# A change to a kernel

A Trainium2 kernel in raw Bass. Each change is traced through the code before it is run; then its result is given, and at the end why.

## The inputs

From the reference program:

~~~python
D_MODEL = 1024
BATCH = 1
SEQ = 2048
DEPTH = 1
N_MIXERS = 3
N_CONV_LAYERS = len(range(0, DEPTH, N_MIXERS))
N_NSA_LAYERS = len(range(1, DEPTH, N_MIXERS))
N_MLA_LAYERS = len(range(2, DEPTH, N_MIXERS))
EPS = 1e-6
NEG = -1e30
BIG = 1e30
ROPE_THETA = 500000.0
CONV_WIDTH = 31
NSA_HEADS = 16
NSA_KV_GROUPS = 4
NSA_HEAD_DIM = D_MODEL // NSA_HEADS
NSA_ROT_DIM = NSA_HEAD_DIM // 4
CMP_BLOCK = 32
CMP_STRIDE = 16
SLC_BLOCK = 64
SLC_TOP_N = 16
WINDOW = 512
NSA_Q_BLOCK = 64
NSA_Q_DIM = NSA_HEADS * NSA_HEAD_DIM
NSA_KV_DIM = NSA_KV_GROUPS * NSA_HEAD_DIM
NSA_SIZES = [NSA_Q_DIM] + [NSA_KV_DIM] * 6 + [3 * NSA_HEADS]
NSA_IN = sum(NSA_SIZES)
NSA_SPLITS = [int(v) for v in np.cumsum(NSA_SIZES)[:-1]]
MLA_HEADS = 16
MLA_Q_LORA = 384
MLA_KV_LORA = 256
MLA_NOPE = 64
MLA_ROPE = 32
MLA_V = 64
MLA_QK = MLA_NOPE + MLA_ROPE
MLA_IN = MLA_Q_LORA + MLA_KV_LORA + MLA_ROPE
MLA_Q_BLOCK = 128
N_EXPERTS = 16
N_GROUPS = 4
EXPERTS_PER_GROUP = N_EXPERTS // N_GROUPS
~~~

The reference program's inputs, by name, type and shape:

~~~text
x: float32 [1, 2048, 1024]
c: float32 [1, 1024]
norm_mix_g: float32 [1, 1024]
norm_ffn_g: float32 [1, 1024]
w_ada: float32 [1, 1024, 6144]
b_ada: float32 [1, 6144]
conv_w_pw1: float32 [1, 1024, 2048]
conv_b_pw1: float32 [1, 2048]
conv_w_dw: float32 [1, 31, 1024]
conv_b_dw: float32 [1, 1024]
conv_ln_g: float32 [1, 1024]
conv_ln_b: float32 [1, 1024]
conv_w_pw2: float32 [1, 1024, 1024]
conv_b_pw2: float32 [1, 1024]
nsa_w_in: float32 [0, 1024, 2608]
nsa_w_cmp1: float32 [0, 2, 32, 64, 64]
nsa_w_cmp2: float32 [0, 2, 64, 64]
nsa_cmp_pos: float32 [0, 2, 32, 64]
nsa_q_gain: float32 [0, 64]
nsa_k_gain: float32 [0, 3, 64]
nsa_w_out: float32 [0, 1024, 1024]
mla_w_in: float32 [0, 1024, 672]
mla_q_lat_g: float32 [0, 384]
mla_kv_lat_g: float32 [0, 256]
mla_w_uq: float32 [0, 384, 1536]
mla_w_ukv: float32 [0, 256, 2048]
mla_q_gain: float32 [0, 96]
mla_k_gain: float32 [0, 96]
mla_w_out: float32 [0, 1024, 1024]
router_w: float32 [1024, 16]
router_bias: float32 [16]
moe_w_in: float32 [1, 16, 1024, 1024]
moe_w_out: float32 [1, 16, 512, 1024]
~~~

## The kernel

This version passes the check below. Parts that the changes do not touch are left out, as marked.

~~~python
from contextlib import ExitStack
import concourse.bass as bass
from concourse import mybir
F32 = mybir.dt.float32
F32R = mybir.dt.float32r
F16 = mybir.dt.float16
BF16 = mybir.dt.bfloat16
I32 = mybir.dt.int32
ALU = mybir.AluOpType
ACT = mybir.ActivationFunctionType
AX_X = mybir.AxisListType.X
P = 128
EPS = 1e-6
BIG = 1e30
def kernel_program(nc, x, c, norm_mix_g, norm_ffn_g, w_ada, b_ada, conv_w_pw1, conv_b_pw1, conv_w_dw,
                   conv_b_dw, conv_ln_g, conv_ln_b, conv_w_pw2, conv_b_pw2, router_w, router_bias,
                   moe_w_in, moe_w_out, out):
    _, S, D = x.shape
    KD = D // P
    TB = 512
    NB = S // TB
    TT = TB // P
    NT = S // P
    CW = conv_w_dw.shape[1]
    HIST = CW - 1
    NP = KD // 2
    E = router_w.shape[1]
    NG = 4
    EG = E // NG
    DE = moe_w_out.shape[2]
    KE = DE // P
    MT = 2 * S // P + E - 1
    MTP = MT + 1
    H = D // 2
    NR = 4
    NPIECE = w_ada.shape[2] // H
    x1_dram = nc.dram_tensor("x1_scratch", (S, D), F32, kind="Internal").ap()
    h2_dram = nc.dram_tensor("h2_scratch", (S, D), F32, kind="Internal").ap()
    y_dram = nc.dram_tensor("y_scratch", (MT * P, D), F32, kind="Internal").ap()
    keep = ExitStack()
    with keep:
        def sem(name, ctx=keep):
            return ctx.enter_context(nc.semaphore(name))
        def sb(name, shape, dt=F32, ctx=keep):
            return ctx.enter_context(nc.sbuf_tensor(name, shape, dt))
# ... lines 46 to 48 left out
        bank = [keep.enter_context(nc.psum_tensor(f"bank{i}", [P, 512], F32)) for i in range(8)]
        conv = ExitStack()
        with conv:
            def cb(name, shape, dt=F32):
                return sb(name, shape, dt, conv)
            def cs(name):
                return sem(name, conv)
            ps_a, ps_g = [bank[0], bank[1]], [bank[2], bank[3]]
# ... lines 57 to 64 left out
            ybuf = cb("ybuf", [P, TT, D])
            xr = cb("xr", [P, 2, D])
            h2 = cb("h2", [P, 2, D])
            h2T = cb("h2T", [P, KD, P])
            sig = cb("sig", [P, 2, TB])
            sq = cb("sq", [P, 2, TB])
            rstd = cb("rstd", [P, TB])
            eps_col = cb("eps_col", [P, 1])
            junk = cb("junk", [P, 2, D], BF16)
            gb_row = cb("gb_row", [P, D])
            G2_row = cb("G2_row", [P, D])
            sh2_row = cb("sh2_row", [P, D])
            ones_mean = cb("ones_mean", [P, P])
            ones_row = cb("ones_row", [1, P])
            vec_rows = cb("vec_rows", [7 * KD, P])
            vec = cb("vec", [P, 7 * KD])
            wdw_rows = cb("wdw_rows", [CW, D])
            wdw = cb("wdw", [P, KD, CW])
            csil = cb("csil", [P, KD])
            cols = cb("cols", [P, 2 * KD])
            rw = cb("rw", [P, KD, E])
            small = cb("small", [P, 8, TT])
            half = cb("half", [P, TT])
            V_NG, V_B1, V_BDW, V_LG, V_LB, V_C = 0, KD, 3 * KD, 4 * KD, 5 * KD, 6 * KD
            ada = [v, s]
            csil_bc = xr[:, 0, :].rearrange("p (k m) -> p k m", k=KD)
            bada = [h2[:, 1, i * H:(i + 1) * H] for i in range(2)]
            sh1_row, sc1_row = ybuf[:, 0, :], ybuf[:, 1, :]
            g1_row = ybuf[:, 2, :]
            b2_row, ng2_row = ybuf[:, 3, :], h2[:, 0, :]
            mod_rows = [sh1_row, sc1_row, g1_row, sh2_row[:], G2_row[:], g2_row[:]]
            ss1, r1, ss2, r2 = (small[:, i, :] for i in range(4))
            m1, m2 = small[:, 4, :], small[:, 5, :]
            consts = cs("consts")
            ident0 = cs("ident0")
# ... lines 100 to 109 left out
            xr_in = [cs(f"xr_in{i}") for i in range(2)]
            ss1_done, rstd1_done, xn_done = cs("ss1_done"), cs("rstd1_done"), cs("xn_done")
            ms1_done, ms2_done = cs("ms1_done"), cs("ms2_done")
            t_full = [cs(f"t_full{i}") for i in range(2)]
            t_free = [cs(f"t_free{i}") for i in range(2)]
            g_full, a_full = cs("g_full"), cs("a_full")
            sig_done, glu_done = cs("sig_done"), cs("glu_done")
            tap_done, hist_done = cs("tap_done"), cs("hist_done")
            mean_full, ln1_done = cs("mean_full"), cs("ln1_done")
            sq_done, var_step = cs("sq_done"), cs("var_step")
            std_done, rstd_done, ln2_done, silu_done = cs("std_done"), cs("rstd_done"), cs("ln2_done"), cs("silu_done")
            y_full, y_free = cs("y_full"), cs("y_free")
            x1_done, ss2_done, rstd2_done = cs("x1_done"), cs("ss2_done"), cs("rstd2_done")
            h2_half, h2_done = cs("h2_half"), cs("h2_done")
            x1_out = [cs(f"x1_out{i}") for i in range(TT)]
            h2_out = [cs(f"h2_out{i}") for i in range(2)]
            def before_x(b):
                if b < 2:
                    return 4 * b, 4 * b
                return 12 * b - 16, 8 * b - 8
            def before_router(q):
                absent = 4 * max(0, q + 3 - NB)
                return 12 * q + 12 - absent, 8 * q + 12 - absent
            def tile_rows(ap, b, i):
                return ap[b * TB + i * P:b * TB + (i + 1) * P, :]
            x_rows = x.rearrange("o s d -> (o s) d")
            block = conv.enter_context(nc.Block())
            def load_x(sp, b):
                for i in range(TT):
                    sp.dma_start(xt[:, i, :], tile_rows(x_rows, b, i)).then_inc(x_in[i], 16)
            def load_w1(sp, b, p):
                for cc in range(2):
                    if b or p:
                        sp.wait_ge(a_full, KD * b + 2 * p + cc - 1)
                    ch = 2 * p + cc
                    for ag in range(2):
                        col = ag * D + ch * P
                        sp.dma_start(w1[:, cc, :, ag, :], conv_w_pw1[0, :, col:col + P].rearrange(
                            "(k p) m -> p k m", p=P)).then_inc(w1_in[cc], 16)
            def load_xr(sp, q, tiles):
                for i in tiles:
                    if i >= 2:
                        sp.wait_ge(x1_done, TT * q + i - 1)
                    else:
                        sp.wait_ge(x1_done, TT * q)
                    sp.dma_start(xr[:, i % 2, :], tile_rows(x_rows, q, i)).then_inc(xr_in[i % 2], 16)
            def sp_block(sp, b, first=False, last=False):
                for p in range(1, NP):
                    load_w1(sp, b, p)
# ... lines 159 to 168 left out
            def _(sp):
                vecs = [(norm_mix_g, V_NG, KD), (conv_b_pw1, V_B1, 2 * KD), (conv_b_dw, V_BDW, KD),
                        (conv_ln_g, V_LG, KD), (conv_ln_b, V_LB, KD), (c, V_C, KD)]
                for t, at, n in vecs:
                    sp.dma_start(vec_rows[at:at + n, :], t.rearrange("o (k p) -> (o k) p", p=P)).then_inc(vec_in, 16)
                sp.dma_start(wdw_rows[:], conv_w_dw[0]).then_inc(vec_in, 16)
                sp.dma_start(rw[:], router_w.rearrange("(k p) e -> p k e", p=P)).then_inc(vec_in, 16)
                sp.dma_start(b2_row, conv_b_pw2.to_broadcast([P, D])).then_inc(vec_in, 16)
                sp.dma_start(ng2_row, norm_ffn_g.to_broadcast([P, D])).then_inc(vec_in, 16)
                for j in range(NPIECE):
                    if j >= 2:
                        sp.wait_ge(mods_row, j - 1)
                    sp.dma_start(ada[j % 2][:], w_ada[0].rearrange("(k p) n -> p k n", p=P)[:, :, j * H:(j + 1) * H]).then_inc(ada_in[j % 2], 16)
                    sp.dma_start(bada[j % 2], b_ada[:, j * H:(j + 1) * H].to_broadcast([P, H])).then_inc(ada_in[j % 2], 16)
                    if j == 1:
                        load_x(sp, 0)
                sp.dma_start(w2[:], conv_w_pw2[0].rearrange("(k p) n -> p k n", p=P)).then_inc(w2_in, 16)
                load_w1(sp, 0, 0)
                for b in range(NB):
                    sp_block(sp, b, first=b == 0, last=b == NB - 1)
                load_xr(sp, NB - 1, range(TT))
                for i in range(TT):
                    sp.wait_ge(x1_out[i], 16 * NB)
                for i in range(2):
                    sp.wait_ge(h2_out[i], 16 * NB * TT // 2)
            def rstd_of_x(pool, b):
                pool.wait_ge(ss1_done, TT * (b + 1))
                pool.tensor_scalar(m1, ss1, 1.0 / D, EPS, ALU.mult, ALU.add).then_inc(ms1_done, 1)
                pool.wait_ge(ms1_done, b + 1)
                pool.wait_ge(xn_done, TT * b)
                pool.tensor_tensor(r1, m1, half[:], ALU.pow).then_inc(rstd1_done, 1)
            def pool_post(pool, q):
                for j in range(2):
                    for i in (2 * j, 2 * j + 1):
                        pool.wait_ge(x1_done, TT * q + i + 1)
                        pool.dma_start(tile_rows(x1_dram, q, i), ybuf[:, i, :]).then_inc(x1_out[i], 16)
                    pool.wait_ge(ss2_done, TT * q + 2 * j + 2)
                    pair = slice(2 * j, 2 * j + 2)
                    pool.tensor_scalar(m2[:, pair], ss2[:, pair], 1.0 / D, EPS, ALU.mult, ALU.add).then_inc(ms2_done, 1)
                    pool.wait_ge(ms2_done, 2 * q + j + 1)
                    pool.wait_ge(h2_half, TT * q)
                    pool.tensor_tensor(r2[:, pair], m2[:, pair], half[:, pair], ALU.pow).then_inc(rstd2_done, 1)
                    for i in (2 * j, 2 * j + 1):
                        pool.wait_ge(h2_done, TT * q + i + 1)
                        pool.dma_start(tile_rows(h2_dram, q, i), h2[:, i % 2, :]).then_inc(h2_out[i % 2], 16)
            def pool_block(pool, b, first=False, last=False):
                if not last:
                    rstd_of_x(pool, b + 1)
                if not first:
                    pool_post(pool, b - 1)
            @block.gpsimd
            def _(pool):
                pool.memset(ident[:], 0.0).then_inc(ident0, 1)
                pool.wait_ge(ident0, 1)
                pool.affine_select(out=ident[:], in_=ident[:], compare_op=ALU.not_equal, fill=1.0, base=0,
                                   pattern=[[-1, P]], channel_multiplier=1).then_inc(consts, 1)
                pool.memset(ones_mean[:], 1.0 / D).then_inc(consts, 1)
                pool.memset(ones_row[:], 1.0).then_inc(consts, 1)
                pool.memset(half[:], -0.5).then_inc(consts, 1)
                pool.memset(u[:, :, 0:HIST], 0.0).then_inc(consts, 1)
                pool.wait_ge(consts, 5)
                rstd_of_x(pool, 0)
                for b in range(NB):
                    pool_block(pool, b, first=b == 0, last=b == NB - 1)
                pool_post(pool, NB - 1)
            def transpose_x(pe, b):
                pe.wait_ge(xn_done, TT * (b + 1))
                for k in range(KD):
                    n = before_x(b)[k % 2] + k // 2
                    if n:
                        pe.wait_ge(t_free[k % 2], n)
                    for i in range(TT):
                        last = pe.transpose(ps_t[k % 2][:, i * P:(i + 1) * P], xt[:, i, k * P:(k + 1) * P], ident[:])
                    last.then_inc(t_full[k % 2], 1)
            def pointwise1(pe, b, p):
                if p == 0:
                    for t in range(2):
                        pe.wait_ge(t_free[t], before_x(b)[t] + 4)
                for cc in range(2):
                    pe.wait_ge(w1_in[cc], 32 * (NP * b + p + 1))
                    if b or p:
                        pe.wait_ge(glu_done, KD * b + 2 * p + cc - 1)
                    for ps, ag, full in ((ps_g, 1, g_full), (ps_a, 0, a_full)):
                        for k in range(KD):
                            last = pe.matmul(ps[cc][:], w1[:, cc, k, ag, :], hT[:, k, :], start=(k == 0), stop=(k == KD - 1))
                        last.then_inc(full, 1)
            def mean(pe, b, p):
                pe.wait_ge(tap_done, 2 * CW * (NP * b + p + 1))
                for cc in range(2):
                    ch = 2 * p + cc
                    last = pe.matmul(ps_m[:], ones_mean[:], v[:, ch, :], start=(ch == 0), stop=(ch == KD - 1))
                if p == NP - 1:
                    last.then_inc(mean_full, 1)
            def variance(pe, q):
                pe.wait_ge(ln1_done, KD * (q + 1))
                for k in range(KD):
                    pe.wait_ge(sq_done, KD * q + k + 1)
                    pe.matmul(ps_m[:], ones_mean[:], sq[:, k % 2, :], start=(k == 0), stop=(k == KD - 1)).then_inc(var_step, 1)
            def pointwise2(pe, q, i):
                if i == 0:
                    pe.wait_ge(silu_done, KD * (q + 1))
                for h in range(2):
                    pe.wait_ge(y_free, 2 * TT * q + 2 * i + h)
                    cols_h = slice(h * H, (h + 1) * H)
                    for k in range(KD):
                        pe.matmul(ps_y[:], s[:, k, i * P:(i + 1) * P], w2[:, k, cols_h], start=(k == 0), stop=False)
                    pe.matmul(ps_y[:], ones_row[:], gb_row[0:1, cols_h], start=False, stop=True).then_inc(y_full, 1)
            def router(pe, q, i):
                n0, n1 = before_router(q)[0] + 2 * i, before_router(q)[1] + i
                pe.wait_ge(h2_done, TT * q + i + 1)
                for t, n in ((0, n0), (1, n1)):
                    pe.wait_ge(t_free[t], n)
                    for k in range(4):
                        at = (4 * t + k) * P
                        last = pe.transpose(ps_t[t][:, k * P:(k + 1) * P], h2[:, i % 2, at:at + P], ident[:])
                    last.then_inc(t_full[t], 1)
                pe.wait_ge(t_free[0], n0 + 1)
                pe.wait_ge(t_free[1], n1 + 1)
                for k in range(KD):
                    last = pe.matmul(ps_t[0][:, 0:E], h2T[:, k, :], rw[:, k, :], start=(k == 0), stop=(k == KD - 1))
                last.then_inc(t_full[0], 1)
            def pe_block(pe, b, first=False, last=False):
                q = b - 1
                pointwise1(pe, b, 1)
                if not first:
                    variance(pe, q)
                    pe.wait_ge(std_done, b)
                mean(pe, b, 0)
                pointwise1(pe, b, 2)
                if not first:
                    pointwise2(pe, q, 0)
                mean(pe, b, 1)
                pointwise1(pe, b, 3)
                if not first:
                    pointwise2(pe, q, 1)
                    pointwise2(pe, q, 2)
                mean(pe, b, 2)
                if not first:
                    pointwise2(pe, q, 3)
                if not last:
                    transpose_x(pe, b + 1)
                    pointwise1(pe, b + 1, 0)
                mean(pe, b, 3)
                if not first:
                    for i in range(TT):
                        router(pe, q, i)
            @block.tensor
            def _(pe):
                pe.wait_ge(consts, 3)
                pe.wait_ge(vec_in, 160)
                pe.transpose(ps_t[0][:, 0:7 * KD], vec_rows[:], ident[0:7 * KD, 0:7 * KD]).then_inc(pro_t, 1)
                for k in range(KD):
                    last = pe.transpose(ps_t[1][:, k * CW:(k + 1) * CW], wdw_rows[:, k * P:(k + 1) * P], ident[0:CW, 0:CW])
                last.then_inc(pro_t, 1)
                pe.wait_ge(pro_v, 3)
                for j in range(NPIECE):
                    pe.wait_ge(ada_in[j % 2], 32 * (j // 2 + 1))
                    if j >= 2:
                        pe.wait_ge(mods_row, j - 1)
                    for k in range(KD):
                        last = pe.matmul(ps_a[j % 2][:], csil_bc[:, k, :], ada[j % 2][:, k, :], start=(k == 0), stop=(k == KD - 1))
                    last.then_inc(mods_full, 1)
                    if j == 3:
                        pe.wait_ge(mods_row, 4)
                        for r, row in enumerate((sh1_row, sc1_row)):
                            for n in range(2):
                                if n or r:
                                    pe.wait_ge(pro_v, 3 + 2 * r + n)
                                for k in range(4):
                                    at = (4 * n + k) * P
                                    last = pe.transpose(ps_g[0][:, k * P:(k + 1) * P], row[:, at:at + P], ident[:])
                                last.then_inc(pro_t, 1)
                transpose_x(pe, 0)
                pe.wait_ge(mods_row, NPIECE)
                pe.wait_ge(pro_v, 7)
                pointwise1(pe, 0, 0)
                for b in range(NB):
                    pe_block(pe, b, first=b == 0, last=b == NB - 1)
                variance(pe, NB - 1)
                for i in range(TT):
                    pointwise2(pe, NB - 1, i)
                for i in range(TT):
                    router(pe, NB - 1, i)
            def squares_of_x(act, b):
                for i in range(TT):
                    act.wait_ge(x_in[i], 16 * (b + 1))
                    act.wait_ge(ss1_done, TT * b + i)
                    act.activation(junk[:, 0, :], xt[:, i, :], ACT.Square, accum_out=ss1[:, i:i + 1]).then_inc(ss1_done, 1)
            def scale_x(act, b):
                act.wait_ge(rstd1_done, b + 1)
                for i in range(TT):
                    act.activation(xt[:, i, :], xt[:, i, :], ACT.Copy, scale=r1[:, i:i + 1]).then_inc(xn_done, 1)
# ... lines 361 to 366 left out
            def sigmoids(act, b, p):
                for cc in range(2):
                    ch = 2 * p + cc
                    act.wait_ge(g_full, KD * b + ch + 1)
                    if b or p:
                        act.wait_ge(glu_done, KD * b + ch - 1)
                    act.activation(sig[:, cc, :], ps_g[cc][:], ACT.Sigmoid,
                                   bias=vec[:, V_B1 + KD + ch:V_B1 + KD + ch + 1]).then_inc(sig_done, 1)
            def act_norm(act, q):
                for k in range(KD):
                    act.wait_ge(ln1_done, KD * q + k + 1)
                    act.wait_ge(var_step, KD * q + max(k - 1, 0))
                    act.activation(sq[:, k % 2, :], s[:, k, :], ACT.Square).then_inc(sq_done, 1)
                act.wait_ge(var_step, KD * (q + 1))
                act.wait_ge(ln2_done, KD * q)
                act.activation(rstd[:], ps_m[:], ACT.Sqrt, bias=eps_col[:]).then_inc(std_done, 1)
            def act_silu(act, q):
                for k in range(KD):
                    act.wait_ge(ln2_done, KD * q + k + 1)
                    act.activation(s[:, k, :], s[:, k, :], ACT.Silu, bias=vec[:, V_LB + k:V_LB + k + 1],
                                   scale=vec[:, V_LG + k:V_LG + k + 1]).then_inc(silu_done, 1)
            def copy_y(act, q, i):
                act.wait_ge(x1_out[i], 16 * q)
                act.wait_ge(h2_done, TT * q)
                for h in range(2):
                    act.wait_ge(y_full, 2 * TT * q + 2 * i + h + 1)
                    act.copy(ybuf[:, i, h * H:(h + 1) * H], ps_y[:]).then_inc(y_free, 1)
            def square_x1(act, q, i):
                act.wait_ge(x1_done, TT * q + i + 1)
                act.wait_ge(ms2_done, 2 * q)
                act.wait_ge(ss2_done, TT * q + i)
                act.activation(junk[:, 1, :], ybuf[:, i, :], ACT.Square, accum_out=ss2[:, i:i + 1]).then_inc(ss2_done, 1)
            def copy_router(act, q, i):
                n0, n1 = before_router(q)[0] + 2 * i, before_router(q)[1] + i
                for t, n in ((0, n0), (1, n1)):
                    act.wait_ge(t_full[t], n + 1)
                    act.copy(h2T[:, 4 * t:4 * t + 4, :].rearrange("p k m -> p (k m)"), ps_t[t][:]).then_inc(t_free[t], 1)
                act.wait_ge(t_full[0], n0 + 2)
                act.copy(logits[:, q * TT + i, :], ps_t[0][:, 0:E]).then_inc(t_free[0], 1)
            def act_block(act, b, first=False, last=False):
                q = b - 1
                if not first:
                    act_norm(act, q)
                sigmoids(act, b, 1)
                if not first:
                    act_silu(act, q)
                sigmoids(act, b, 2)
                if not first:
                    copy_y(act, q, 0)
                if not last:
                    squares_of_x(act, b + 1)
                    scale_x(act, b + 1)
                sigmoids(act, b, 3)
                if not first:
                    copy_y(act, q, 1)
                    copy_y(act, q, 2)
                    square_x1(act, q, 0)
                    square_x1(act, q, 1)
                    copy_y(act, q, 3)
                if not last:
                    copy_h(act, b + 1)
                if not first:
                    for i in range(2, TT):
                        square_x1(act, q, i)
                if not last:
                    sigmoids(act, b + 1, 0)
                if not first:
                    for i in range(TT):
                        copy_router(act, q, i)
            @block.scalar
            def _(act):
                act.wait_ge(pro_v, 1)
                act.activation(csil[:], vec[:, V_C:V_C + KD], ACT.Silu).then_inc(pro_a, 1)
                squares_of_x(act, 0)
                act.wait_ge(pro_v, 8)
                scale_x(act, 0)
                copy_h(act, 0)
                sigmoids(act, 0, 0)
                for b in range(NB):
                    act_block(act, b, first=b == 0, last=b == NB - 1)
                act_norm(act, NB - 1)
                act_silu(act, NB - 1)
                for i in range(TT):
                    copy_y(act, NB - 1, i)
                for i in range(TT):
                    square_x1(act, NB - 1, i)
                for i in range(TT):
                    copy_router(act, NB - 1, i)
            def glu(dve, b, p):
                if b:
                    dve.wait_ge(hist_done, NP * b)
                for cc in range(2):
                    ch = 2 * p + cc
                    dve.wait_ge(sig_done, KD * b + ch + 1)
                    dve.wait_ge(a_full, KD * b + ch + 1)
                    dve.scalar_tensor_tensor(out=u[:, ch, HIST:], in0=ps_a[cc][:], scalar=vec[:, V_B1 + ch:V_B1 + ch + 1],
                                             in1=sig[:, cc, :], op0=ALU.add, op1=ALU.mult).then_inc(glu_done, 1)
            def taps(dve, b, p, j0, j1):
                for j in range(j0, j1):
                    for cc in range(2):
                        ch = 2 * p + cc
                        n = 2 * CW * (NP * b + p) + 2 * j + cc
                        if j == 0:
                            dve.wait_ge(glu_done, KD * b + ch + 1)
                            dve.tensor_scalar(v[:, ch, :], u[:, ch, 0:TB], wdw[:, ch, 0:1], vec[:, V_BDW + ch:V_BDW + ch + 1],
                                              ALU.mult, ALU.add).then_inc(tap_done, 1)
                        else:
                            dve.wait_ge(tap_done, n - 1)
                            dve.scalar_tensor_tensor(out=v[:, ch, :], in0=u[:, ch, j:j + TB], scalar=wdw[:, ch, j:j + 1],
                                                     in1=v[:, ch, :], op0=ALU.mult, op1=ALU.add).then_inc(tap_done, 1)
                if j1 == CW:
                    dve.wait_ge(tap_done, 2 * CW * (NP * b + p + 1))
                    chs = slice(2 * p, 2 * p + 2)
                    dve.tensor_copy(u[:, chs, 0:HIST], u[:, chs, TB:TB + HIST]).then_inc(hist_done, 1)
            def layer_norm1(dve, q):
                dve.wait_ge(mean_full, q + 1)
                dve.wait_ge(y_full, 2 * TT * q)
                for k in range(KD):
                    dve.tensor_tensor(s[:, k, :], v[:, k, :], ps_m[:], ALU.subtract).then_inc(ln1_done, 1)
            def layer_norm2(dve, q):
                dve.wait_ge(std_done, q + 1)
                dve.reciprocal(rstd[:], rstd[:]).then_inc(rstd_done, 1)
                dve.wait_ge(rstd_done, q + 1)
                for k in range(KD):
                    dve.tensor_tensor(s[:, k, :], s[:, k, :], rstd[:], ALU.mult).then_inc(ln2_done, 1)
            def residual(dve, q, i):
                dve.wait_ge(y_free, 2 * TT * q + 2 * i + 2)
                dve.wait_ge(xr_in[i % 2], 16 * (2 * q + i // 2 + 1))
                dve.tensor_tensor(ybuf[:, i, :], ybuf[:, i, :], xr[:, i % 2, :], ALU.add).then_inc(x1_done, 1)
            def second_norm(dve, q, i):
                dve.wait_ge(rstd2_done, 2 * q + i // 2 + 1)
                dve.wait_ge(h2_out[i % 2], 16 * (2 * q + i // 2))
                if i >= 2:
                    dve.wait_ge(t_full[1], before_router(q)[1] + i - 1)
                elif q:
                    dve.wait_ge(t_full[1], before_router(q - 1)[1] + TT)
                dve.scalar_tensor_tensor(out=h2[:, i % 2, :], in0=ybuf[:, i, :], scalar=r2[:, i:i + 1], in1=G2_row[:],
                                         op0=ALU.mult, op1=ALU.mult).then_inc(h2_half, 1)
                dve.wait_ge(h2_half, TT * q + i + 1)
                dve.tensor_tensor(h2[:, i % 2, :], h2[:, i % 2, :], sh2_row[:], ALU.add).then_inc(h2_done, 1)
            def dve_block(dve, b, first=False, last=False):
                q = b - 1
                if not first:
                    layer_norm1(dve, q)
                    dve.wait_ge(ln1_done, KD * b)
                taps(dve, b, 0, 0, CW)
                if not first:
                    layer_norm2(dve, q)
                glu(dve, b, 1)
                taps(dve, b, 1, 0, CW)
                glu(dve, b, 2)
                taps(dve, b, 2, 0, CW)
                glu(dve, b, 3)
                if first:
                    taps(dve, b, 3, 0, CW)
                else:
                    residual(dve, q, 0)
                    residual(dve, q, 1)
                    taps(dve, b, 3, 0, 12)
                    second_norm(dve, q, 0)
                    second_norm(dve, q, 1)
                    taps(dve, b, 3, 12, 24)
                    residual(dve, q, 2)
                    residual(dve, q, 3)
                    taps(dve, b, 3, 24, CW)
                if not last:
                    glu(dve, b + 1, 0)
                if not first:
                    second_norm(dve, q, 2)
                    second_norm(dve, q, 3)
            @block.vector
            def _(dve):
                dve.memset(eps_col[:], EPS).then_inc(pro_a, 1)
                dve.wait_ge(pro_t, 1)
                dve.tensor_copy(vec[:], ps_t[0][:, 0:7 * KD]).then_inc(pro_v, 1)
                dve.wait_ge(pro_t, 2)
                dve.tensor_copy(wdw[:].rearrange("p k j -> p (k j)"), ps_t[1][:, 0:KD * CW]).then_inc(pro_v, 1)
                dve.wait_ge(pro_a, 2)
                dve.tensor_copy(csil_bc, csil[:].unsqueeze(2).to_broadcast([P, KD, P])).then_inc(pro_v, 1)
                for j in range(NPIECE):
                    dve.wait_ge(mods_full, j + 1)
                    dve.tensor_tensor(mod_rows[j // 2][:, (j % 2) * H:(j % 2 + 1) * H], ps_a[j % 2][:], bada[j % 2],
                                      ALU.add).then_inc(mods_row, 1)
                    if j == 3:
                        for n in range(4):
                            dve.wait_ge(pro_t, 3 + n)
                            dve.tensor_copy(cols[:, 4 * n:4 * n + 4],
                                            ps_g[0][:].rearrange("p (k m) -> p k m", k=4)[:, :, 0]).then_inc(pro_v, 1)
                        dve.wait_ge(pro_v, 7)
                        dve.scalar_tensor_tensor(out=cols[:, KD:], in0=cols[:, KD:], scalar=1.0, in1=vec[:, V_NG:V_NG + KD],
                                                 op0=ALU.add, op1=ALU.mult).then_inc(pro_v, 1)
                dve.wait_ge(mods_row, NPIECE)
                dve.wait_ge(vec_in, 160)
                dve.scalar_tensor_tensor(out=G2_row[:], in0=G2_row[:], scalar=1.0, in1=ng2_row, op0=ALU.add,
                                         op1=ALU.mult).then_inc(pro_v, 1)
                dve.tensor_tensor(gb_row[:], b2_row, g1_row, ALU.mult).then_inc(pro_v, 1)
                dve.wait_ge(w2_in, 16)
                for k in range(KD):
                    dve.tensor_tensor(w2[:, k, :], w2[:, k, :], g1_row, ALU.mult).then_inc(pro_v, 1)
                dve.wait_ge(pro_v, 10 + KD)
                dve.wait_ge(consts, 5)
                glu(dve, 0, 0)
                for b in range(NB):
                    dve_block(dve, b, first=b == 0, last=b == NB - 1)
                layer_norm1(dve, NB - 1)
                layer_norm2(dve, NB - 1)
                for i in range(TT):
                    residual(dve, NB - 1, i)
                for i in range(TT):
                    second_norm(dve, NB - 1, i)
        moe = ExitStack()
        with moe:
            def mb(name, shape, dt=F32):
                return sb(name, shape, dt, moe)
            def ms(name):
                return sem(name, moe)
            NE = NT * E
            wi = mb("wi", [P, KD, 2 * DE])
            wo = mb("wo", [P, KE, D])
            wi_h, wi_l = mb("wi_h", [P, KD, 2 * DE], F32R), mb("wi_l", [P, KD, 2 * DE], F32R)
# ... lines 587 to 664 left out
            POOL_IN, POOL_OUT = (2, 5), (2,)
            def expert_of(eng, t):
                return 0 if isinstance(t, int) and t == 0 else eng.value_load(texp_i[0:1, bass.ds(t, 1)], min_val=0, max_val=E - 1)
            def first_of_expert(eng, t):
                return eng.value_load(fresh_i[0:1, bass.ds(t, 1)], min_val=0, max_val=1)
            def wait_lo(eng, what, e, k):
                pool_k, n, sem_pool, sem_dve = ((POOL_IN, KD, wil_pool, wil_dve) if what == "in" else
                                                (POOL_OUT, KE, wol_pool, wol_dve))
                mine = [j for j in range(n) if (j in pool_k) == (k in pool_k)]
                eng.wait_ge(sem_pool if k in pool_k else sem_dve, len(mine) * e + mine.index(k) + 1)
            def make_lo(eng, what, e, on_pool):
                for k in range(KD if what == "in" else KE):
                    if (k in (POOL_IN if what == "in" else POOL_OUT)) != on_pool:
                        continue
                    if what == "in":
                        eng.wait_ge(wih_done, KD * e + k + 1)
                        if on_pool:
                            eng.sem_inc(pool_pass, 1)
                        eng.tensor_tensor(wi_l[:, k, :], wi[:, k, :], wi_h[:, k, :].bitcast(F32), ALU.subtract).then_inc(
                            wil_pool if on_pool else wil_dve, 1)
                    else:
                        eng.wait_ge(woh_done, KE * e + k + 1)
                        if on_pool:
                            eng.sem_inc(pool_pass, 1)
                        eng.tensor_tensor(wo_l[:, k, :], wo[:, k, :], wo_h[:, k, :].bitcast(F32), ALU.subtract).then_inc(
                            wol_pool if on_pool else wol_dve, 1)
            def split_lo(eng, what, t, on_pool):
                with eng.If(first_of_expert(eng, t)):
                    make_lo(eng, what, expert_of(eng, t), on_pool)
            def make_hi(act, what, e, t, first=False):
                for k in range(KD if what == "in" else KE):
                    if what == "in":
# ... lines 697 to 705 left out
            def split_hi(act, what, t):
                with act.If(first_of_expert(act, t)):
                    make_hi(act, what, expert_of(act, t), t)
            def load_x1(sp, n):
                for j in range(NR):
                    sp.wait_ge(out_done[j], 16 * n)
                    sp.dma_start(x1r[:, j, :], x1_dram[bass.ds((NR * n + j) * P, P), :]).then_inc(x1_in[j], 16)
            def expert_in(e, k):
                return moe_w_in[0, bass.ds(e, 1), k * P:(k + 1) * P, :].rearrange("o p n -> (o p) n")
            def expert_out(e, k):
                return moe_w_out[0, bass.ds(e, 1), k * P:(k + 1) * P, :].rearrange("o p n -> (o p) n")
            def load_expert(sp, e, first=False):
                for k in range(KD):
                    if not first:
# ... lines 720 to 726 left out
            def _(sp):
                sp.dma_start(rb[:], router_bias.rearrange("(o e) -> o e", o=1).to_broadcast([P, E])).then_inc(rb_in, 16)
                load_expert(sp, 0, first=True)
                with sp.Fori(1, E) as e:
                    load_expert(sp, e)
                for k in range(KE):
                    wait_lo(sp, "out", E - 1, k)
                load_x1(sp, 0)
                with sp.Fori(1, NT // NR) as n:
                    load_x1(sp, n)
                for j in range(NR):
                    sp.wait_ge(out_done[j], 16 * NT // NR)
# ... lines 739 to 809 left out
            def product(pe, ps, a_h, a_l, b_h, b_l, first, last):
                pe.matmul(ps, a_h, b_h, start=first, stop=False)
                pe.matmul(ps, a_h, b_l, start=False, stop=False)
                return pe.matmul(ps, a_l, b_h, start=False, stop=last)
# ... lines 814 to 853 left out
            def _(pe):
                pe.wait_ge(mconst, 9)
                pe.wait_ge(both_done, 1)
                flat = both[:].rearrange("p t e -> p (t e)")
                pe.matmul(ps_t0[:, 0:NE], below[:], flat, start=True, stop=True)
                pe.matmul(ps_t1[:, 0:NE], ones[:], flat, start=True, stop=True).then_inc(rank_full, 1)
                pe.matmul(ps_r[:, 0:MTP], zeros16[:], zeros16[:, 0:MTP], start=True, stop=False, skip_group_check=True)
                with pe.Fori(0, NT) as i:
                    for w in range(2):
                        pe.wait_ge(sel_done, 4 * i + 2 * w + 2)
                        pe.matmul(ps_r[:, 0:MTP], sel_row[:, w, :], sel_tile[:, w, :], start=False, stop=False,
                                  skip_group_check=True).then_inc(sel_used, 1)
                pe.matmul(ps_r[:, 0:MTP], zeros16[:], zeros16[:, 0:MTP], start=False, stop=True,
                          skip_group_check=True).then_inc(tok_full, 1)
                pe.wait_ge(lists, 1)
                transpose_rows(pe, 0, first=True)
                ffn_in(pe, 0, first=True)
                transpose_rows(pe, 1)
                pe_step(pe, 0)
                with pe.Fori(1, MT - 2) as t:
                    pe_step(pe, t)
                transpose_hidden(pe, MT - 2)
                ffn_in(pe, MT - 1)
                ffn_out(pe, MT - 2)
                transpose_hidden(pe, MT - 1)
                ffn_out(pe, MT - 1)
            def copy_rows(act, t):
                for i, ps in enumerate((ps_t0, ps_t1)):
                    act.wait_ge(xp_full[i], t + 1)
                    act.copy(xT_h[:, 4 * i:4 * i + 4, :].rearrange("p k m -> p (k m)"), ps[:]).then_inc(xh_done[i], 1)
# ... lines 884 to 887 left out
            def copy_hidden(act, t):
                act.wait_ge(hp_full, t + 1)
                act.copy(hidT_h[:].rearrange("p k m -> p (k m)"), ps_h[:]).then_inc(hh_done, 1)
# ... lines 891 to 913 left out
            def _(act):
                act.activation(scores[:], logits[:], ACT.Sigmoid).then_inc(sc_done, 1)
                make_hi(act, "in", 0, 0, first=True)
                make_hi(act, "out", 0, 0, first=True)
                act.wait_ge(lists, 1)
                copy_rows(act, 0)
                split_hi(act, "in", 1)
                act_gate(act, 0)
                copy_rows(act, 1)
                act_step(act, 0)
                with act.Fori(1, MT - 2) as t:
                    act_step(act, t)
                copy_hidden(act, MT - 2)
                act_gate(act, MT - 1)
                split_hi(act, "out", MT - 1)
                copy_out(act, MT - 2)
                copy_hidden(act, MT - 1)
                copy_out(act, MT - 1)
                weigh(act, 0)
                with act.Fori(1, NT // NR) as n:
                    weigh(act, n)
# ... lines 935 to 989 left out
                def bc_e(ap):
                    return ap.unsqueeze(2).to_broadcast([P, NT, E])
# ... lines 992 to 1081 left out
_INS = ['x', 'c', 'norm_mix_g', 'norm_ffn_g', 'w_ada', 'b_ada', 'conv_w_pw1', 'conv_b_pw1', 'conv_w_dw', 'conv_b_dw',
        'conv_ln_g', 'conv_ln_b', 'conv_w_pw2', 'conv_b_pw2', 'router_w', 'router_bias', 'moe_w_in', 'moe_w_out']
def kernel(**inputs):
# ... lines 1085 to 1090 left out
    for name in _INS:
        a = _np.ascontiguousarray(inputs[name])
        arrays[f"in_{name}_dram"] = a
        args.append(nc.dram_tensor(f"in_{name}_dram", a.shape, _mybir.dt.from_np(a.dtype), kind="ExternalInput").ap())
    shape = tuple(inputs["x"].shape)
    out = nc.dram_tensor("out_0_dram", shape, _mybir.dt.float32, kind="ExternalOutput").ap()
# ... lines 1097 to 1100 left out
~~~

## The check

Each version is built for the chip and then run in the instruction-level simulator with its race detector on. The run must end, and the outputs must be finite and agree with the reference within bounds. A version can fail by a data race, a semaphore race, a deadlock, NaN or inf, wrong values, a read of memory that it has not written, or a refusal by the build. The simulator fills memory that was never written with NaN and refuses most reads of bytes that still belong to an earlier tile.

## Change 1, to the kernel above

~~~diff
--- before.py
+++ after.py
@@ -32,6 +32,7 @@
     MT = 2 * S // P + E - 1
     MTP = MT + 1
     H = D // 2
+    LO = 32
     NR = 4
     NPIECE = w_ada.shape[2] // H
     x1_dram = nc.dram_tensor("x1_scratch", (S, D), F32, kind="Internal").ap()
@@ -71,11 +72,12 @@
             rstd = cb("rstd", [P, TB])
             eps_col = cb("eps_col", [P, 1])
             junk = cb("junk", [P, 2, D], BF16)
-            gb_row = cb("gb_row", [P, D])
+            gb_row = cb("gb_row", [P, D], F32R)
             G2_row = cb("G2_row", [P, D])
             sh2_row = cb("sh2_row", [P, D])
             ones_mean = cb("ones_mean", [P, P])
-            ones_row = cb("ones_row", [1, P])
+            ones_hl = cb("ones_hl", [LO + 1, P], F32R)
+            chsum = cb("chsum", [P, TB])
             vec_rows = cb("vec_rows", [7 * KD, P])
             vec = cb("vec", [P, 7 * KD])
             wdw_rows = cb("wdw_rows", [CW, D])
@@ -116,7 +118,9 @@
             sig_done, glu_done = cs("sig_done"), cs("glu_done")
             tap_done, hist_done = cs("tap_done"), cs("hist_done")
             mean_full, ln1_done = cs("mean_full"), cs("ln1_done")
-            sq_done, var_step = cs("sq_done"), cs("var_step")
+            sq_done, var_full = cs("sq_done"), cs("var_full")
+            vsum_step, sqsum_step = cs("vsum_step"), cs("sqsum_step")
+            NSUM = KD - 1
             std_done, rstd_done, ln2_done, silu_done = cs("std_done"), cs("rstd_done"), cs("ln2_done"), cs("silu_done")
             y_full, y_free = cs("y_full"), cs("y_free")
             x1_done, ss2_done, rstd2_done = cs("x1_done"), cs("ss2_done"), cs("rstd2_done")
@@ -197,25 +201,52 @@
                 pool.wait_ge(ms1_done, b + 1)
                 pool.wait_ge(xn_done, TT * b)
                 pool.tensor_tensor(r1, m1, half[:], ALU.pow).then_inc(rstd1_done, 1)
-            def pool_post(pool, q):
-                for j in range(2):
-                    for i in (2 * j, 2 * j + 1):
-                        pool.wait_ge(x1_done, TT * q + i + 1)
-                        pool.dma_start(tile_rows(x1_dram, q, i), ybuf[:, i, :]).then_inc(x1_out[i], 16)
-                    pool.wait_ge(ss2_done, TT * q + 2 * j + 2)
-                    pair = slice(2 * j, 2 * j + 2)
-                    pool.tensor_scalar(m2[:, pair], ss2[:, pair], 1.0 / D, EPS, ALU.mult, ALU.add).then_inc(ms2_done, 1)
-                    pool.wait_ge(ms2_done, 2 * q + j + 1)
-                    pool.wait_ge(h2_half, TT * q)
-                    pool.tensor_tensor(r2[:, pair], m2[:, pair], half[:, pair], ALU.pow).then_inc(rstd2_done, 1)
-                    for i in (2 * j, 2 * j + 1):
-                        pool.wait_ge(h2_done, TT * q + i + 1)
-                        pool.dma_start(tile_rows(h2_dram, q, i), h2[:, i % 2, :]).then_inc(h2_out[i % 2], 16)
+            def sum_v(pool, b, p):
+                pool.wait_ge(tap_done, 2 * CW * (NP * b + p + 1))
+                if p == 0:
+                    pool.wait_ge(var_full, b)
+                    pool.tensor_tensor(chsum[:], v[:, 0, :], v[:, 1, :], ALU.add).then_inc(vsum_step, 1)
+                else:
+                    for ch in (2 * p, 2 * p + 1):
+                        pool.wait_ge(vsum_step, NSUM * b + ch - 1)
+                        pool.tensor_tensor(chsum[:], chsum[:], v[:, ch, :], ALU.add).then_inc(vsum_step, 1)
+            def sum_squares(pool, q):
+                pool.wait_ge(mean_full, q + 1)
+                for k in range(1, KD):
+                    pool.wait_ge(sq_done, KD * q + k + 1)
+                    if k > 1:
+                        pool.wait_ge(sqsum_step, NSUM * q + k - 1)
+                    pool.tensor_tensor(chsum[:], sq[:, 0, :] if k == 1 else chsum[:], sq[:, k % 2, :],
+                                       ALU.add).then_inc(sqsum_step, 1)
+            def store_x1(pool, q, j):
+                for i in (2 * j, 2 * j + 1):
+                    pool.wait_ge(x1_done, TT * q + i + 1)
+                    pool.dma_start(tile_rows(x1_dram, q, i), ybuf[:, i, :]).then_inc(x1_out[i], 16)
+                pool.wait_ge(ss2_done, TT * q + 2 * j + 2)
+                pair = slice(2 * j, 2 * j + 2)
+                pool.tensor_scalar(m2[:, pair], ss2[:, pair], 1.0 / D, EPS, ALU.mult, ALU.add).then_inc(ms2_done, 1)
+                pool.wait_ge(ms2_done, 2 * q + j + 1)
+                pool.wait_ge(h2_half, TT * q)
+                pool.tensor_tensor(r2[:, pair], m2[:, pair], half[:, pair], ALU.pow).then_inc(rstd2_done, 1)
+            def store_h2(pool, q, j):
+                for i in (2 * j, 2 * j + 1):
+                    pool.wait_ge(h2_done, TT * q + i + 1)
+                    pool.dma_start(tile_rows(h2_dram, q, i), h2[:, i % 2, :]).then_inc(h2_out[i % 2], 16)
             def pool_block(pool, b, first=False, last=False):
+                if not first:
+                    sum_squares(pool, b - 1)
+                sum_v(pool, b, 0)
                 if not last:
                     rstd_of_x(pool, b + 1)
-                if not first:
-                    pool_post(pool, b - 1)
+                sum_v(pool, b, 1)
+                sum_v(pool, b, 2)
+                if not first:
+                    store_x1(pool, b - 1, 0)
+                    store_h2(pool, b - 1, 0)
+                    store_x1(pool, b - 1, 1)
+                sum_v(pool, b, 3)
+                if not first:
+                    store_h2(pool, b - 1, 1)
             @block.gpsimd
             def _(pool):
                 pool.memset(ident[:], 0.0).then_inc(ident0, 1)
@@ -223,14 +254,19 @@
                 pool.affine_select(out=ident[:], in_=ident[:], compare_op=ALU.not_equal, fill=1.0, base=0,
                                    pattern=[[-1, P]], channel_multiplier=1).then_inc(consts, 1)
                 pool.memset(ones_mean[:], 1.0 / D).then_inc(consts, 1)
-                pool.memset(ones_row[:], 1.0).then_inc(consts, 1)
+                pool.memset(ones_hl[:], 0.0).then_inc(consts, 1)
                 pool.memset(half[:], -0.5).then_inc(consts, 1)
                 pool.memset(u[:, :, 0:HIST], 0.0).then_inc(consts, 1)
                 pool.wait_ge(consts, 5)
+                pool.memset(ones_hl[0:1, :], 1.0).then_inc(consts, 1)
+                pool.memset(ones_hl[LO:LO + 1, :], 1.0).then_inc(consts, 1)
                 rstd_of_x(pool, 0)
                 for b in range(NB):
                     pool_block(pool, b, first=b == 0, last=b == NB - 1)
-                pool_post(pool, NB - 1)
+                sum_squares(pool, NB - 1)
+                for j in range(2):
+                    store_x1(pool, NB - 1, j)
+                    store_h2(pool, NB - 1, j)
             def transpose_x(pe, b):
                 pe.wait_ge(xn_done, TT * (b + 1))
                 for k in range(KD):
@@ -252,27 +288,24 @@
                         for k in range(KD):
                             last = pe.matmul(ps[cc][:], w1[:, cc, k, ag, :], hT[:, k, :], start=(k == 0), stop=(k == KD - 1))
                         last.then_inc(full, 1)
-            def mean(pe, b, p):
-                pe.wait_ge(tap_done, 2 * CW * (NP * b + p + 1))
-                for cc in range(2):
-                    ch = 2 * p + cc
-                    last = pe.matmul(ps_m[:], ones_mean[:], v[:, ch, :], start=(ch == 0), stop=(ch == KD - 1))
-                if p == NP - 1:
-                    last.then_inc(mean_full, 1)
+            def mean(pe, b):
+                pe.wait_ge(vsum_step, NSUM * (b + 1))
+                pe.wait_ge(std_done, b)
+                pe.matmul(ps_m[:], ones_mean[:], chsum[:], start=True, stop=True).then_inc(mean_full, 1)
             def variance(pe, q):
                 pe.wait_ge(ln1_done, KD * (q + 1))
-                for k in range(KD):
-                    pe.wait_ge(sq_done, KD * q + k + 1)
-                    pe.matmul(ps_m[:], ones_mean[:], sq[:, k % 2, :], start=(k == 0), stop=(k == KD - 1)).then_inc(var_step, 1)
+                pe.wait_ge(sqsum_step, NSUM * (q + 1))
+                pe.matmul(ps_m[:], ones_mean[:], chsum[:], start=True, stop=True).then_inc(var_full, 1)
             def pointwise2(pe, q, i):
                 if i == 0:
                     pe.wait_ge(silu_done, KD * (q + 1))
+                    pe.wait_ge(consts, 7)
                 for h in range(2):
                     pe.wait_ge(y_free, 2 * TT * q + 2 * i + h)
                     cols_h = slice(h * H, (h + 1) * H)
                     for k in range(KD):
                         pe.matmul(ps_y[:], s[:, k, i * P:(i + 1) * P], w2[:, k, cols_h], start=(k == 0), stop=False)
-                    pe.matmul(ps_y[:], ones_row[:], gb_row[0:1, cols_h], start=False, stop=True).then_inc(y_full, 1)
+                    pe.matmul(ps_y[:], ones_hl[:], gb_row[0:LO + 1, cols_h], start=False, stop=True).then_inc(y_full, 1)
             def router(pe, q, i):
                 n0, n1 = before_router(q)[0] + 2 * i, before_router(q)[1] + i
                 pe.wait_ge(h2_done, TT * q + i + 1)
@@ -292,23 +325,19 @@
                 pointwise1(pe, b, 1)
                 if not first:
                     variance(pe, q)
-                    pe.wait_ge(std_done, b)
-                mean(pe, b, 0)
                 pointwise1(pe, b, 2)
                 if not first:
                     pointwise2(pe, q, 0)
-                mean(pe, b, 1)
                 pointwise1(pe, b, 3)
                 if not first:
                     pointwise2(pe, q, 1)
                     pointwise2(pe, q, 2)
-                mean(pe, b, 2)
                 if not first:
                     pointwise2(pe, q, 3)
                 if not last:
                     transpose_x(pe, b + 1)
                     pointwise1(pe, b + 1, 0)
-                mean(pe, b, 3)
+                mean(pe, b)
                 if not first:
                     for i in range(TT):
                         router(pe, q, i)
@@ -345,10 +374,14 @@
                 for b in range(NB):
                     pe_block(pe, b, first=b == 0, last=b == NB - 1)
                 variance(pe, NB - 1)
-                for i in range(TT):
-                    pointwise2(pe, NB - 1, i)
-                for i in range(TT):
-                    router(pe, NB - 1, i)
+                pointwise2(pe, NB - 1, 0)
+                pointwise2(pe, NB - 1, 1)
+                pointwise2(pe, NB - 1, 2)
+                router(pe, NB - 1, 0)
+                router(pe, NB - 1, 1)
+                pointwise2(pe, NB - 1, 3)
+                router(pe, NB - 1, 2)
+                router(pe, NB - 1, 3)
             def squares_of_x(act, b):
                 for i in range(TT):
                     act.wait_ge(x_in[i], 16 * (b + 1))
@@ -375,9 +408,9 @@
             def act_norm(act, q):
                 for k in range(KD):
                     act.wait_ge(ln1_done, KD * q + k + 1)
-                    act.wait_ge(var_step, KD * q + max(k - 1, 0))
+                    act.wait_ge(sqsum_step, NSUM * q + (max(k - 3, 0) + 1 if k >= 2 else 0))
                     act.activation(sq[:, k % 2, :], s[:, k, :], ACT.Square).then_inc(sq_done, 1)
-                act.wait_ge(var_step, KD * (q + 1))
+                act.wait_ge(var_full, q + 1)
                 act.wait_ge(ln2_done, KD * q)
                 act.activation(rstd[:], ps_m[:], ACT.Sqrt, bias=eps_col[:]).then_inc(std_done, 1)
             def act_silu(act, q):
@@ -446,12 +479,19 @@
                     act_block(act, b, first=b == 0, last=b == NB - 1)
                 act_norm(act, NB - 1)
                 act_silu(act, NB - 1)
-                for i in range(TT):
-                    copy_y(act, NB - 1, i)
-                for i in range(TT):
-                    square_x1(act, NB - 1, i)
-                for i in range(TT):
-                    copy_router(act, NB - 1, i)
+                q = NB - 1
+                copy_y(act, q, 0)
+                copy_y(act, q, 1)
+                square_x1(act, q, 0)
+                square_x1(act, q, 1)
+                copy_y(act, q, 2)
+                copy_router(act, q, 0)
+                copy_router(act, q, 1)
+                square_x1(act, q, 2)
+                copy_y(act, q, 3)
+                square_x1(act, q, 3)
+                copy_router(act, q, 2)
+                copy_router(act, q, 3)
             def glu(dve, b, p):
                 if b:
                     dve.wait_ge(hist_done, NP * b)
@@ -559,21 +599,27 @@
                 dve.wait_ge(vec_in, 160)
                 dve.scalar_tensor_tensor(out=G2_row[:], in0=G2_row[:], scalar=1.0, in1=ng2_row, op0=ALU.add,
                                          op1=ALU.mult).then_inc(pro_v, 1)
-                dve.tensor_tensor(gb_row[:], b2_row, g1_row, ALU.mult).then_inc(pro_v, 1)
+                dve.tensor_tensor(b2_row, b2_row, g1_row, ALU.mult).then_inc(pro_v, 1)
+                dve.wait_ge(pro_v, 10)
+                dve.tensor_copy(gb_row[:], b2_row).then_inc(pro_v, 1)
+                dve.wait_ge(pro_v, 11)
+                dve.tensor_tensor(gb_row[LO:LO + 1, :], b2_row[LO:LO + 1, :], gb_row[LO:LO + 1, :].bitcast(F32),
+                                  ALU.subtract).then_inc(pro_v, 1)
                 dve.wait_ge(w2_in, 16)
                 for k in range(KD):
                     dve.tensor_tensor(w2[:, k, :], w2[:, k, :], g1_row, ALU.mult).then_inc(pro_v, 1)
-                dve.wait_ge(pro_v, 10 + KD)
+                dve.wait_ge(pro_v, 12 + KD)
                 dve.wait_ge(consts, 5)
                 glu(dve, 0, 0)
                 for b in range(NB):
                     dve_block(dve, b, first=b == 0, last=b == NB - 1)
                 layer_norm1(dve, NB - 1)
                 layer_norm2(dve, NB - 1)
-                for i in range(TT):
+                for i in (0, 2):
                     residual(dve, NB - 1, i)
-                for i in range(TT):
+                    residual(dve, NB - 1, i + 1)
                     second_norm(dve, NB - 1, i)
+                    second_norm(dve, NB - 1, i + 1)
         moe = ExitStack()
         with moe:
             def mb(name, shape, dt=F32):
~~~

### Trace

1. The hunks in order.
   - `LO = 32` is added.
   - `gb_row` becomes F32R. `ones_row` gives way to `ones_hl` [33, 128] F32R. `chsum` [P, 512] F32 is new.
   - `var_step` gives way to `var_full`, `vsum_step`, `sqsum_step`; `NSUM` = 7.
   - Pool: `pool_post` is split into `store_x1`/`store_h2`; `sum_v` and `sum_squares` are added; memsets of `ones_hl` raise `consts` to 7.
   - PE: `mean` and `variance` become one matmul each over `chsum`; the bias matmul has K=33; the tail interleaves `router` with `pointwise2`.
   - ACT: `act_norm` waits change; the tail is reordered.
   - DVE: `gb_row` is built as high and low parts, `pro_v` ends at 12+KD; the tail is reordered.
   Sizes: NB=4, TT=4, KD=8, NP=4, CW=31.

2. Counts of `vsum_step`. p=0 gives one increment (v0+v1), and p=1..3 give two each: 7 per block. At b=0, ch=2 waits 1, ch=3 waits 2, and ch=7 waits 6. At b=3, ch=7 waits 27. `mean` waits 7(b+1), so 7 and 28. Each add waits for the one before it, so the read-after-write on `chsum` is ordered.

3. Counts of `sqsum_step`. k=1..7 gives 7 per q; k waits 7q+k-1. ACT reuses `sq[:, k % 2, :]`: k=2 and k=3 need the first add and wait 7q+1; k=4 overwrites the slot read by add k=2 and waits 7q+2; k=5 waits 7q+3; k=7 needs add k=5 (the fifth) and waits 7q+5. For k=0,1 the wait is 7q, all of the previous q. Every slot reuse is covered.

4. Does `chsum` have a hazard between its two uses? `sum_squares(q)` first waits `mean_full` q+1, so the mean matmul has read it. `sum_v(b,0)` waits `var_full` b, raised by variance(b-1). Both handovers are ordered, and for b=0 the wait is 0 with nothing earlier. The first write is a full [P, 512] add, so no byte is read unwritten.

5. `v` is now read by Pool. The next writer is `taps(b+1, 0, ...)`, which follows `layer_norm1(b)`, whose `dve.wait_ge(mean_full, q + 1)` implies `vsum_step` 7(b+1). Pool reads after `tap_done` 62(4b+p+1), the full count for that p. Closed both ways.

6. `ps_m`: mean(b) waits `std_done` b, so ACT's Sqrt has read the variance. variance(q) waits `ln1_done` 8(q+1), so DVE has read the mean. ACT reads after `var_full` q+1. No two engines meet in that bank. Its declaration is left out, yet eight banks and the names in use fit one bank each.

7. Deadlock in a middle block, b=1, q=0. Pool: `sum_squares(0)` needs mean(0) and ACT's squares, both earlier work. `sum_v(1,0)` needs `taps(1,0)` and variance(0). `rstd_of_x(2)` needs `squares_of_x(2)`, behind `copy_y(0,0)`, behind PE `pointwise2(0,0)`, behind silu and `layer_norm2`, which follows `taps(1,0)`; none waits on later Pool work.
   `store_x1(0,0)` needs residuals 0 and 1 and `square_x1` 0 and 1; `store_h2(0,0)` needs `second_norm` 0 and 1, which need only `rstd2_done` 1. `store_x1(0,1)` needs `square_x1` 2 and 3, which ACT runs after `copy_h(2)`; that needs `transpose_x(2)`, placed on PE before `mean(1)`. This is the tight spot: mean(1) waits for `sum_v(1,3)`, behind `store_x1(0,1)`, and everything that store needs precedes mean(1) on PE. The DVE side needs residuals 2 and 3 and the end of the taps; `second_norm` 2 and 3 come later and need router(0,0), after mean(1). `store_h2(0,1)` comes after `sum_v(1,3)`. No cycle.
   `pointwise1(2,0)` waits `glu_done` 15 and 16, met by `glu(1,3)`. The body of `sp_block` is partly left out, and it is unchanged.

8. First block: `sum_v(0,0)`, then `rstd_of_x(1)` waits `ss1_done` 8, produced after `sigmoids(0,2)`. That needs `glu(0,1)` and PE's `pointwise1(0,2)`. Last block: no `rstd_of_x`, then `sum_squares(3)` on mean(3). The order holds.

9. Tail, q=3. ACT does copy_y 0 and 1, squares 0 and 1, copy_y 2, routers 0 and 1, square 2, copy_y 3, square 3, routers 2 and 3. Square 0 needs residual 0. `pointwise2(3,2)` half 0 needs `y_free` 28, half 1 needs 29; copy_y 2 supplies 29. Router 0 needs `h2_done` 13: `second_norm` 0, after `rstd2_done` 7, after squares 0 and 1. Residual 2 needs `y_free` 30 and an `xr` load gated by `x1_done` 13. Square 2 needs residual 2, and copy_y 3 follows; residual 3 needs `y_free` 32. `second_norm(3,2)` needs `h2_out[0]` 112, from `store_h2(3,0)`, which Pool runs before `store_x1(3,1)`, and `t_full[1]` 29 from router 0. The `t_free` counts follow router order 0..3 on PE and ACT alike. It runs to the end.

10. `pro_v`: 9 after `G2_row`, 10 after the product into `b2_row`, 11 after the copy, 12 after the subtract, 20 after eight w2 products; the final wait is 12+8=20. The two inner waits order the DVE chain, which the Trainium skill (VectorE: DVE Perf Modes) says needs a semaphore even on one engine. Printed waits elsewhere stop at 8. Lines of `copy_h` and `sp_block` are left out.
    `b2_row` is `ybuf[:, 3, :]`; ACT overwrites it only after a chain that starts behind the wait for 20.

11. `ones_hl`: zero fill, `wait_ge(consts, 5)`, then rows 0 and 32 set to 1.0; PE waits `consts` 7. All 33 rows are written. `gb_row[0:33]` is written in full by `tensor_copy`; row 32 becomes the product minus its rounded value. All rows of `b2_row` are equal since it was broadcast, so row 0 plus row 32 gives the bias, and rows 1..31 are finite times zero. Values hold.

12. Legality. Partition 32 is a quadrant start, and both SBUF inputs of the subtract start there, so the two-quadrant hazard does not arise. F32R outputs and `.bitcast(F32)` have the form of `wi_l`/`wi_h`. Pool touches only SBUF in its adds, as required. The bias matmul pairs F32R with F32R, inside a group whose other products have operands declared in left-out lines; accumulation is in fp32 PSUM. Whether the builder takes a memset on F32R, the Trainium skill does not say.

13. Space: printed conv tensors come to about 71,100 bytes per partition before the change. With hidden `xt`, `w1`, `w2`, `hT`, `u`, `v`, `s` inferred from use (132,032) and `ident`, `g2_row`, `logits` (5,632), the total is about 208,760; `chsum` adds 2,048, giving about 210,800 against about 208 KiB (224 KiB less 16 KiB, per the Trainium skill's SBUF page). It fits narrowly, though the hidden declarations are inferred.

14. Weighing: every count and order traced closes. The riskiest new access is Pool's reuse of `chsum` for two sums, closed by `pool.wait_ge(var_full, b)` and `pool.wait_ge(mean_full, q + 1)`. What remains is a build refusal over F32R memset or space. The forecast is a pass.

Verdict before the run: it passes the check (chance of passing: 86 in 100).

### Result

The version was refused by the build.

~~~text
AssertionError: memset: ap has dtype dt.float32r, which MEMSET cannot write (the compiler back end fails NEFF generation with NCC_IXCG864, an ISA check); memset a float32 bitcast of the access pattern instead, ap.bitcast(dt.float32), which fills it with the constant's float32 bits (a float32r matmul truncates the low 12 mantissa bits of whatever the tile holds)
  line 1143, in kernel: kernel_program(nc, *args, out)
  line 250, in kernel_program: @block.gpsimd
  line 257, in _: pool.memset(ones_hl[:], 0.0).then_inc(consts, 1)
~~~

## Trying a fix

Steps 12 and 14 left an F32R memset open as a refusal. The message says MEMSET cannot write `dt.float32r`; line 257 is the zero fill of `ones_hl`. The memsets of rows 0 and `LO` share the slip. All three need float32 bitcasts, keeping the tile F32R for the matmul.

~~~diff
--- before.py
+++ after.py
@@ -255,10 +255,10 @@
                                    pattern=[[-1, P]], channel_multiplier=1).then_inc(consts, 1)
                 pool.memset(ones_mean[:], 1.0 / D).then_inc(consts, 1)
-                pool.memset(ones_hl[:], 0.0).then_inc(consts, 1)
+                pool.memset(ones_hl[:].bitcast(F32), 0.0).then_inc(consts, 1)
                 pool.memset(half[:], -0.5).then_inc(consts, 1)
                 pool.memset(u[:, :, 0:HIST], 0.0).then_inc(consts, 1)
                 pool.wait_ge(consts, 5)
-                pool.memset(ones_hl[0:1, :], 1.0).then_inc(consts, 1)
-                pool.memset(ones_hl[LO:LO + 1, :], 1.0).then_inc(consts, 1)
+                pool.memset(ones_hl[0:1, :].bitcast(F32), 1.0).then_inc(consts, 1)
+                pool.memset(ones_hl[LO:LO + 1, :].bitcast(F32), 1.0).then_inc(consts, 1)
                 rstd_of_x(pool, 0)
                 for b in range(NB):
~~~

All three memsets now write float32, and the float32 bits of 0.0 and 1.0 have zero low 12 mantissa bits, so truncation changes nothing. `consts` still ends at 7 and no space is added. A later fault may have been hidden: the F32R bias matmul inside the `ps_y` group, whose other operands are declared in left-out lines. The traced counts close, so a pass is likely. Chance of passing: 86 in 100.

The patched version failed with a data race.

~~~text
RaceCondition: Serialization hazard (Pool instruction with Q7 core 0 writing SBUF partitions 32-47 then Pool instruction with Q7 core 2 writing SBUF partitions 32-47): the earlier instruction is Pool instruction #13 and engine Pool is only synchronized with Pool instructions through #11 when the current instruction issues; two Q7 cores both reading, or both writing, the same 16 SBUF partitions at the same time can corrupt data and hang the Pool engine (seen on trn2 hardware). Make the Pool engine wait for the earlier instruction's completion before it issues the current one.
Earlier instruction:
I-261 :  PL Memset out=[dt.float32@ones_hl_set+4096:[[128, 1], [1, 128]]] mode=Const constant=1065353216  update:S[consts]++1
Current instruction:
[cut]
~~~

### A second try, on top of the first

The first cause was right and its patch held: the build now accepts the memsets, and a fault that the refusal hid shows. The earlier instruction, Pool #13, is the memset of `ones_hl[LO:LO + 1, :]`. Cores count from the operand's start partition, 32, so core 0 writes partitions 32-47. Pool is synchronized only through #11, consistent with its wait for `consts` 5 before the row memsets. The current instruction's text is cut; it is likely the `tensor_scalar` into `m1` in `rstd_of_x`, which starts at partition 0 and gives 32-47 to core 2. Its wait on `ss1_done` does not cover the memset. The repair must order both row memsets before the next Pool compute instruction: a wait for 5 + 2 = 7 there does that. The other Pool operands printed for this stage start at partition 0.

~~~diff
--- before.py
+++ after.py
@@ -261,4 +261,5 @@
                 pool.memset(ones_hl[0:1, :].bitcast(F32), 1.0).then_inc(consts, 1)
                 pool.memset(ones_hl[LO:LO + 1, :].bitcast(F32), 1.0).then_inc(consts, 1)
+                pool.wait_ge(consts, 7)
                 rstd_of_x(pool, 0)
                 for b in range(NB):
~~~

The wait is satisfied by Pool's own seven increments, all issued before it, so it cannot deadlock, and it completes the memset at partition 32 before `rstd_of_x` issues. The two row memsets themselves both use core 0 and need nothing between them. No count or space changes. A remaining risk is a later fault that this stop hid, such as one in the `chsum` handovers or the mixed `ps_y` group; the traced orders make a pass likely. Chance of passing: 86 in 100.

The patched version passed the check.

The run confirms that both patches together pass the check; the patched version was not run on a chip. They cure the two faults: the F32R tile, its values and the count of 7 stay. The second try says that the repair must order both row memsets. Only the memset of row `LO` had to be ordered: in the memset of row 0, as in an operand that starts at partition 0, core 0 has partitions 0-15. The wait for 7 covers both because they raise the same semaphore. The wait gives up only the overlap of the two row memsets with the Pool work after them. It could equally stand in `rstd_of_x`, before the `tensor_scalar` into `m1`. No run tested the row bitcasts without the full fill's.

## Why change 1 failed

MEMSET cannot write float32r, a rule that the first message states. The removed `pool.memset(ones_row[:], 1.0)` was legal because `ones_row` had the default F32.

The second fault has its own rule, stated in the second message: of two Pool instructions in which different Q7 cores both read, or both write, the same 16 partitions, the earlier must have completed before Pool issues the later one, which takes a wait or an explicit drain between them. The cores are counted from the start partition of the operand, so an operand that starts at partition 32 divides the partitions differently from one that starts at 0. The passing kernel was protected because every printed Pool compute operand of the conv stage starts at partition 0; the memset of row `LO` is the first that does not. The hazard is real on trn2, where it can corrupt data and hang the Pool engine.

On a chip. The build refuses this version, so no program exists and nothing reaches a chip.

The trace in hindsight. Steps 12 and 14 saw the first risk, and step 14 still forecast a pass with the point left open. The precedent in step 12, that F32R outputs "have the form of `wi_l`/`wi_h`", does not carry over to a memset: the printed `wi_l` is written by `eng.tensor_tensor`, and the two opcodes need not accept the same dtypes. The printed code showed the sign: in the passing kernel every printed memset whose target's declaration is also printed (`ones_mean`, `ones_row`, `half`, `eps_col`) fills a tile of the default F32; the declarations of `ident` and `u` are left out.

The second fault was missed. Step 11 followed the row memsets to PE's wait for `consts` 7 but did not ask what orders them against Pool's own next instruction. Step 12 considered partition 32 for the DVE subtract alone. Step 14 is therefore wrong that only a refusal over the F32R memset or space remained, and that the reuse of `chsum` was the riskiest new access. The counts in steps 2, 3, 9 and 10 recompute correctly, and the patched version keeps them.

To carry over. When a change retypes a constant tile to float32r, check each instruction that fills it by opcode: MEMSET is refused for that dtype, while a memset of its float32 bitcast is accepted. When two Pool compute instructions have operands that start at different partitions, in either order, check also whether different Q7 cores both read, or both write, the same 16 partitions; if they do, Pool must wait for the earlier instruction's completion before it issues the later one.
